# A change to a kernel

A Trainium2 kernel in raw Bass. Each change is traced through the code before it is run; then its result is given, and at the end why.

## The inputs

From the reference program:

~~~python
D_MODEL = 1024
BATCH = 1
SEQ = 256
DEPTH = 2
DEC_BATCH = 1
DEC_SEQ = 64
PAST_LEN = 512
CHUNK = 64
N_HEADS = 8
HEAD_DIM = 64
D_ATTN = N_HEADS * HEAD_DIM
IDX_HEADS = 8
IDX_DIM = 64
TOPK_MAX = 256
D_CONF = 512
CONF_WIDTH = 31
D_SC = 512
SC_WIDTH = 3
N_BRANCH = 3
D_BRANCH = 512
D_FF = 2816
N_EXPERTS = 8
TOP_K_EXPERTS = 2
D_FF_EXPERT = 1408
N_DENSE = (DEPTH + 1) // 2
N_MOE = DEPTH // 2
EPS = 1e-6
SPLIT_SIZES = (D_ATTN, HEAD_DIM, HEAD_DIM, IDX_HEADS * IDX_DIM, IDX_DIM, IDX_HEADS,
               2 * D_CONF, 3 * D_SC, N_BRANCH * D_MODEL)
D_IN = D_ATTN + 2 * HEAD_DIM + IDX_HEADS * IDX_DIM + IDX_DIM + IDX_HEADS + 2 * D_CONF + 3 * D_SC + N_BRANCH * D_MODEL
kernel_name = "streaming_hybrid_dsa_conformer_shortconv"
~~~

The reference program's inputs, by name, type and shape:

~~~text
x_prompt: float32 [1, 256, 1024]
x_sample: float32 [1, 64, 1024]
cache_k: float32 [2, 1, 512, 64]
cache_v: float32 [2, 1, 512, 64]
cache_idx_k: float32 [2, 1, 512, 64]
state_conv_conformer: float32 [2, 1, 30, 512]
state_conv_short: float32 [2, 1, 2, 512]
c_prompt: float32 [1, 1024]
c_sample: float32 [1, 1024]
w_ada: float32 [2, 1024, 6144]
b_ada: float32 [2, 6144]
g_norm_mix: float32 [2, 1024]
g_norm_ffn: float32 [2, 1024]
w_in: float32 [2, 1024, 6856]
w_dw_conf: float32 [2, 31, 512]
b_dw_conf: float32 [2, 512]
ln_conf_g: float32 [2, 512]
ln_conf_b: float32 [2, 512]
w_dw_short: float32 [2, 3, 512]
w_branch: float32 [2, 3, 512, 1024]
w_out: float32 [2, 1024, 1024]
w_ffn_in: float32 [1, 1024, 5632]
w_ffn_out: float32 [1, 2816, 1024]
w_router: float32 [1, 1024, 8]
b_router: float32 [1, 8]
w_exp_in: float32 [1, 8, 1024, 2816]
w_exp_out: float32 [1, 8, 1408, 1024]
g_final: float32 [1024]
~~~

## The kernel

This version passes the check below. Parts that the changes do not touch are left out, as marked.

~~~python
from contextlib import ExitStack
import numpy as np
import concourse.bass as bass
from concourse import mybir
F32 = mybir.dt.float32
F32R = mybir.dt.float32r
U32 = mybir.dt.uint32
I32 = mybir.dt.int32
ALU = mybir.AluOpType
ACT = mybir.ActivationFunctionType
AX = mybir.AxisListType.X
P = 128
D = 1024
DC = D // P
TP, TS = 256, 64
T = TP + TS
TW = T + TS
DEPTH = 2
# ... lines 19 to 26 left out
BC = DB // P
CW, SW = 31, 3
DFF, DFE, NE = 2816, 1408, 8
FC, EC = DFF // P, DFE // P
# ... lines 31 to 50 left out
SLOTS = 4
SLOT = 2 * DC * P
UNIT = SLOT
NP = (2 * T - NE) // P + NE
OUT_AT = (0, 1, 2, 3, 4, 5, 7, 9, EC)
CPP = 12 + len(OUT_AT) - 1
AHEAD = 4
GW = (512, 512, DFE - 1024)
# ... lines 59 to 70 stand in the diff
    def ada(l, m):
        nonlocal n
        for h in range(2):
            ring["ada", l, 2 * m + h] = n
            n += 1
    def chunk(stage, l, j):
        nonlocal n, q
        ring[stage, l, j], pair[stage, l, j] = n, q
        n, q = n + 1, q + 1
    for m in range(ADA_FIRST):
        ada(0, m)
# ... lines 82 to 94 stand in the diff
            chunk("gates", l, j)
        for stage in ("short", "attn", "conf", "out"):
            for j in range(4):
                chunk(stage, l, j)
        for stage in ("glu", "cxs", "short", "attn", "conf", "out"):
# ... lines 100 to 109 stand in the diff
            for k in range(CPP):
                chunk("moe", l, k)
    return ring, pair, tmp
def build(nc, x_prompt, x_sample, cache_k, cache_v, cache_idx_k, state_conv_conformer, state_conv_short,
# ... lines 114 to 117 left out
    ring_no, pair_no, tmp_before = plan()
    with ExitStack() as ctx:
        def sb(name, shape, dt=F32):
            return ctx.enter_context(nc.sbuf_tensor(name, shape, dt))
        def sem(name):
            return ctx.enter_context(nc.semaphore(name))
        xT = sb("xT", [P, DC, T])
        tok = sb("tok", [P, 3 * D])
        ring = sb("ring", [P, SLOTS, SLOT])
# ... lines 127 to 129 left out
        tmp = sb("tmp", [P, 2, 2, T])
# ... lines 131 to 163 left out
        def mb(name, shape, dt=F32):
            return mixer.enter_context(nc.sbuf_tensor(name, shape, dt))
# ... lines 166 to 185 left out
        hid_lo = dense.enter_context(nc.sbuf_tensor("hid_lo", [P, FC, T], F32R))
        hid_hi = dense.enter_context(nc.sbuf_tensor("hid_hi", [P, FC, T], F32R))
        h_hi = dense.enter_context(nc.sbuf_tensor("h_hi", [P, DC, T], F32R))
        h_lo = dense.enter_context(nc.sbuf_tensor("h_lo", [P, DC, T], F32R))
        wd_hi = dense.enter_context(nc.sbuf_tensor("wd_hi", [P, 2, UNIT], F32R))
        wd_lo = dense.enter_context(nc.sbuf_tensor("wd_lo", [P, 2, UNIT], F32R))
        dense.close()
        experts = ctx.enter_context(ExitStack())
        def eb(name, shape, dt=F32):
            return experts.enter_context(nc.sbuf_tensor(name, shape, dt))
# ... lines 196 to 229 left out
        attnT = iqT[:, :, 0:T]
        confT = qT
        shortT = u_short[:, :, :].rearrange("p a b -> p (a b)")[:, 0:BC * T].rearrange("p (a b) -> p a b", a=BC)
# ... lines 233 to 240 stand in the diff
        px = ctx.enter_context(nc.psum_tensor("px", [P, 512], F32))
        py = ctx.enter_context(nc.psum_tensor("py", [P, 512], F32))
        consts_ready = sem("consts_ready")
        w_full = [sem(f"w_full{i}") for i in range(SLOTS)]
        chunk_done = sem("chunk_done")
        slot_free = [sem(f"slot_free{i}") for i in range(SLOTS)]
        hi_ready = sem("hi_ready")
        lo_ready = sem("lo_ready")
        hl_ready = sem("hl_ready")
        xg_split = sem("xg_split")
        hidT_split = sem("hidT_split")
        pair_evac = sem("pair_evac")
        tmp_ready = sem("tmp_ready")
        tmp_free = sem("tmp_free")
        c_loaded = sem("c_loaded")
        c_tr = sem("c_tr")
        rows_loaded = [sem(f"rows_loaded{l}") for l in range(DEPTH)]
# ... lines 258 to 265 left out
        x_ready = sem("x_ready")
# ... lines 267 to 282 left out
        stored = sem("stored")
# ... lines 284 to 302 left out
        hid_ready = sem("hid_ready")
# ... lines 304 to 310 left out
        mods_added = sem("mods_added")
# ... lines 312 to 335 left out
        w3 = {"in": w_in.rearrange("l (c p) n -> l p c n", p=P),
# ... lines 337 to 343 left out
        def slot_view(slot, k, n):
            return ring[:, slot, 0:k * n].rearrange("p (k n) -> p k n", k=k)
        def segs(buf, off_p, off_s):
            return [(buf[..., off_p:off_p + TP], slice(0, TP)), (buf[..., off_s:off_s + TS], slice(TP, T))]
# ... lines 348 to 360 stand in the diff
        @block.sync
        def _(sp):
            def load(n, parts, it=None, fills=1):
                if it is not None:
                    sp.wait_ge(slot_free[n % SLOTS], it * fills + n // SLOTS)
                elif n >= SLOTS:
                    sp.wait_ge(slot_free[n % SLOTS], n // SLOTS)
                assert len(parts) == 2
                for dst, src in parts:
                    sp.dma_start(dst, src).then_inc(w_full[n % SLOTS], 16)
            def halves(v, src, k):
                return [(v[:, 0:k // 2], src[:, 0:k // 2]), (v[:, k // 2:k], src[:, k // 2:k])]
# ... lines 373 to 377 left out
            def ada_loads(l, m):
                for h in range(2):
                    n = ring_no["ada", l, 2 * m + h]
                    v = slot_view(n % SLOTS, 4, ADA_COLS)
                    load(n, halves(v, w3["ada"][l][:, 4 * h:4 * h + 4, ADA_COLS * m:ADA_COLS * (m + 1)], 4))
            sp.dma_start(x_tok[:, 0:2, :], x_prompt[0].rearrange("(t p) d -> p t d", p=P)).then_inc(x_loaded, 16)
            sp.dma_start(x_tok[0:TS, 2, :], x_sample[0]).then_inc(x_loaded, 16)
            for m in range(ADA_FIRST):
                ada_loads(0, m)
            for l in range(DEPTH):
                win = w3["in"][l]
                for i, c in enumerate((K0, IK0)):
# ... lines 390 to 397 stand in the diff
                            src = cache[lc, 0].rearrange("(k p) d -> p k d", p=P)
                            for r in range(2):
                                sp.dma_start(craw[:, lc, m, :, r * HD:(r + 1) * HD], src).then_inc(caches_loaded, 16)
# ... lines 401 to 411 left out
                for h, (stage, j) in enumerate(score_steps(l)):
                    n = ring_no[stage, l, j]
                    if stage == "qkv":
                        load(n, cols(n, win, Q0 + 2 * P * (j - 5)))
                    elif stage == "glu":
# ... lines 417 to 424 stand in the diff
                for j in range(12):
                    n = ring_no["gates", l, j]
                    load(n, cols(n, win, GATE0 + 2 * P * j))
                for stage, b in (("short", 2), ("attn", 0), ("conf", 1)):
                    for j in range(4):
                        n = ring_no[stage, l, j]
                        load(n, cols(n, w3["branch"][l, b], 2 * P * j, BC))
                for j in range(4):
# ... lines 433 to 447 stand in the diff
                    n0 = ring_no["moe", l, 0]
                    sp.wait_ge(passes_ready, 1)
                    total = sp.value_load(pass_i[0:1, NP + 1:NP + 2], min_val=5, max_val=NP)
                    fills = CPP // SLOTS
                    with sp.Fori(0, total) as p:
# ... lines 453 to 462 left out
                        for f, f1 in zip(OUT_AT, OUT_AT[1:]):
                            m = f1 - f
                            v = slot_view((n0 + k) % SLOTS, m, D)
                            src = wout_e[:, f:f + m, :]
# ... lines 467 to 506 left out
        def _(pe):
# ... lines 508 to 511 left out
            def w_wait(n, it=None):
                if it is None:
                    pe.wait_ge(w_full[n % SLOTS], 32 * (n // SLOTS + 1))
                else:
                    pe.wait_ge(w_full[n % SLOTS], it * 32 + 32 * (n // SLOTS + 1))
            def pair_wait(q):
                if q >= 2:
                    pe.wait_ge(pair_evac, q - 1)
            def pair_chunk(stage, l, j, rhs, k=DC, blocks=((0, P), (P, P)), each=None, width=2 * P):
                n, q = ring_no[stage, l, j], pair_no[stage, l, j]
                w_wait(n)
                pair_wait(q)
                v = slot_view(n % SLOTS, k, width)
                for b, (c0, m) in enumerate(blocks):
                    for i in range(k):
                        if each is not None and b == 0:
                            each(i)
                        ins = nc.tensor.matmul(mmp[0:m, 2 * (q % 2) + b, 0:T], v[:, i, c0:c0 + m], rhs(i),
                                               start=(i == 0), stop=(i == k - 1))
# ... lines 531 to 537 stand in the diff
                elif g >= 3:
                    pe.wait_ge(mods_added, g - 2)
                sums = ada_sums(l, m)
                for h in range(2):
                    n = ring_no["ada", l, 2 * m + h]
                    w_wait(n)
                    v = slot_view(n % SLOTS, 4, ADA_COLS)
                    for i in range(4):
                        for b in range(4):
                            ins = nc.tensor.matmul(sums[32 * b:32 * b + 32, :], c32[:, 4 * h + i, :],
                                                   v[:, i, P * b:P * (b + 1)], start=(h == 0 and i == 0),
                                                   stop=(h == 1 and i == 3))
                    ins.then_inc(chunk_done, 1)
            def ada_turn(l, m):
                g = ADA_PAIRS * l + m
                pe.wait_ge(mod_copied, g + 1)
                nc.tensor.transpose(ada_turned(l, m), modrow[:, g % 2, :], ident[:]).then_inc(mod_tr, 1)
# ... lines 555 to 561 left out
            def h_rhs(i):
# ... lines 563 to 609 left out
            ada_pair(0, 0)
            norm_sums(0)
            for m in range(1, ADA_FIRST):
                ada_pair(0, m)
                ada_turn(0, m - 1)
# ... lines 615 to 632 stand in the diff
                if l == 0:
                    pe.wait_ge(cache_copied, 7)
                for t in range(3):
                    bank = (lg[:, 0:512], lg[:, 512:1024], px)[t]
                    for dst, src, k in ((0, kT, P), (P, ikT, P), (2 * P, viwT, HD + NH)):
                        ins = nc.tensor.transpose(bank[:, dst:dst + k], src[0:k, t * P:(t + 1) * P], ident[0:k, 0:k])
                    ins.then_inc(kv_tr, 1)
                def score_head(h):
# ... lines 641 to 648 left out
                    nc.tensor.matmul(lg[:, 0:PAST], qs, ikTs[s, l, 0:PAST], start=True, stop=True)
                    nc.tensor.matmul(lg[:, PAST:NKS], qs, ikTs[s, l, PAST:NKS], start=True,
                                     stop=True).then_inc(sc_done, 1)
                for h, (stage, j) in enumerate(score_steps(l)):
# ... lines 653 to 666 stand in the diff
                                                  (u_short, US_P + TP - SH, SH), (u_short, US_S + TS - SH, SH))):
                    bank = (lg[:, 0:512], lg[:, 512:1024], px, py)[s]
                    for j in range(BC):
                        ins = nc.tensor.transpose(bank[0:w, j * P:(j + 1) * P], buf[:, j, c0:c0 + w], ident[:])
# ... lines 671 to 700 left out
                def values(u):
                    g = NUNITS * l + u
                    pe.wait_ge(pt_copied, g + 1)
                    if g:
                        pe.wait_ge(attn_copied, g)
                    for h in range(2):
                        s = slice(HD * h, HD * h + HD)
                        if u < 8:
                            nk = u // 4 + 1
                            ins = group(py[s, 0:P], [(kvtok[:, kc, 2 * P:2 * P + HD],
                                                      probT[:, u % 2, (h * nk + kc) * P:(h * nk + kc + 1) * P])
                                                     for kc in range(nk)])
                        else:
                            c = HD * h
                            prs = [(cv[:, l, kc, :], probT[:, u % 2, kc * P + c:kc * P + c + TS]) for kc in range(4)]
                            prs.append((kvtok[0:TS, 2, 2 * P:2 * P + HD], probT[0:TS, u % 2, 4 * P + c:4 * P + c + TS]))
                            ins = group(py[s, 0:TS], prs)
                    ins.then_inc(av_done, 1)
# ... lines 719 to 734 left out
                for j in range(4):
# ... lines 736 to 741 left out
                    if j == 1:
                        pe.wait_ge(ln_sq, l + 1)
                        group(py[:, 0:T], [(ones[:], hT[:, BC + c, :]) for c in range(BC)]).then_inc(ln_ss, 1)
                    pair_chunk("attn", l, j, lambda i: attnT[:, i, :], BC)
                for j in range(4):
                    pair_chunk("conf", l, j, lambda i: confT[:, i, :], BC,
                               each=(lambda i: pe.wait_ge(conf_ready, BC * l + i + 1)) if j == 0 else None)
                for j in range(4):
                    pair_chunk("out", l, j, lambda i: merged[:, i, :],
                               each=(lambda i: pe.wait_ge(merged_ready, 4 * l + i // 2 + 1)) if j == 0 else None)
                    if j >= 1:
# ... lines 753 to 787 stand in the diff
                            ada_pair(*ADA_AT_FFN[k])
                else:
                    for c in range(DC):
# ... lines 791 to 808 left out
                    rows = (P, P, TS)
# ... lines 810 to 831 left out
                    def hid_transposes(b):
                        bank = (px, py, px)[b]
                        for f in range(4 * b, min(4 * b + 4, EC)):
# ... lines 835 to 841 stand in the diff
                    n0 = ring_no["moe", l, 0]
                    with pe.Fori(0, total) as p:
                        def weights(k, rows_k, w):
                            pe.wait_ge(lo_ready, p * CPP + (S0 + k + 1))
                            return [x[:, k % AHEAD, 0:rows_k * w].rearrange("p (k n) -> p k n", k=rows_k)
                                    for x in (we_hi, we_lo)]
                        def three(bank, x_hi, x_lo, w_hi, w_lo, is_first, is_last):
                            nc.tensor.matmul(bank, x_hi, w_hi, start=is_first, stop=False)
                            nc.tensor.matmul(bank, x_hi, w_lo, start=False, stop=False)
                            return nc.tensor.matmul(bank, x_lo, w_hi, start=False, stop=is_last)
                        pe.wait_ge(xg_split, p + 1)
                        k = 0
                        for g, w in enumerate(GW):
                            for role in range(2):
                                bank = mmp[:, 2 * (g % 2) + role, 0:w]
# ... lines 857 to 861 left out
                                for r in range(0, DC, 4):
                                    hi, lo = weights(k, 4, w)
# ... lines 864 to 884 left out
                        for f0, f1 in zip(OUT_AT, OUT_AT[1:]):
                            hi, lo = weights(k, f1 - f0, D)
# ... lines 887 to 918 left out
        def _(act):
            copy = nc.scalar.copy
# ... lines 921 to 939 left out
            def ada_evac(l, m):
                g = ADA_PAIRS * l + m
                for h in range(2):
                    chunk_wait(ring_no["ada", l, 2 * m + h])
                if g >= 2:
                    act.wait_ge(mod_tr, g - 1)
                copy(modrow[:, g % 2, :], ada_sums(l, m)).then_inc(mod_copied, 1)
            def mods_bias(l, m):
                act.wait_ge(mod_tr, ADA_PAIRS * l + m + 1)
                for b in range(4):
                    j = 4 * m + b
                    ins = nc.scalar.activation(mods[:, l, j, :], ada_turned(l, m)[:, 32 * b:32 * b + 2], ACT.Identity,
                                               bias=vec[:, l, R_BADA + j:R_BADA + j + 1])
                ins.then_inc(mods_added, 1)
# ... lines 954 to 979 left out
            def to_tmp(stage, l, j, f0, f1, t, split=False):
# ... lines 981 to 984 left out
                nc.scalar.activation(tmp[:, t % 2, 1, :], pair(stage, l, j, 1), f1).then_inc(tmp_ready, 1)
                act.wait_ge(tmp_ready, t + 1)
                act.sem_inc(pair_evac, 1)
            for l in range(DEPTH):
# ... lines 989 to 992 left out
                if l == 0:
# ... lines 994 to 998 left out
                    act.dma_start(wr[:], w_router[0].rearrange("(c p) e -> p c e", p=P)).then_inc(router_loaded, 16)
                    act.dma_start(br[:], b_router[0:1, :]).then_inc(router_loaded, 16)
                    for m in range(1, ADA_FIRST):
# ... lines 1002 to 1023 stand in the diff
                if l:
                    act.wait_ge(stored, 16 * 10 * l)
                for t in range(3):
                    act.wait_ge(kv_tr, 3 * l + t + 1)
                    bank = (lg[:, 0:512], lg[:, 512:1024], px)[t]
                    copy(kvtok[:, t, :], bank[:, 0:328]).then_inc(kv_copied, 1)
                act.wait_ge(kv_copied, 3 * (l + 1))
                for dst_p, dst_s, c0 in ((pk, sk, 0), (pik, sik, P), (pv, sv, 2 * P)):
                    act.dma_start(dst_p[l, 0].rearrange("(t p) d -> p t d", p=P),
                                  kvtok[:, 0:2, c0:c0 + HD]).then_inc(stored, 16)
                    act.dma_start(dst_s[l, 0], kvtok[0:TS, 2, c0:c0 + HD]).then_inc(stored, 16)
# ... lines 1035 to 1042 left out
                for h, (stage, j) in enumerate(score_steps(l)):
                    if h < NH:
                        relu_head(h)
                    if stage == "qkv":
                        chunk_wait(ring_no[stage, l, j])
                        copy(qT[:, 2 * (j - 5), :], pair(stage, l, j, 0))
                        copy(qT[:, 2 * (j - 5) + 1, :], pair(stage, l, j, 1)).then_inc(pair_evac, 1)
# ... lines 1050 to 1059 stand in the diff
                    copy(bgate[:, 2 * j + 1, :], pair("bgate", l, j, 1)).then_inc(pair_evac, 1)
                for s, (w, dst) in enumerate(((CH, pconf), (CH, sconf), (SH, pshort), (SH, sshort))):
                    act.wait_ge(st_tr, 4 * l + s + 1)
                    bank = (lg[:, 0:512], lg[:, 512:1024], px, py)[s]
                    copy(st_out[0:w, s, :], bank[0:w, :]).then_inc(st_copied, 1)
                    act.wait_ge(st_copied, 4 * l + s + 1)
                    act.dma_start(dst[l, 0], st_out[0:w, s, :]).then_inc(stored, 16)
                def attn_copy(u):
                    act.wait_ge(av_done, NUNITS * l + u + 1)
                    if u < 8:
                        dst, src = attnT[:, u % 4, (u // 4) * P:(u // 4 + 1) * P], py[:, 0:P]
                    else:
                        dst, src = attnT[:, u - 8, TP:T], py[:, 0:TS]
                    copy(dst, src).then_inc(attn_copied, 1)
# ... lines 1074 to 1105 left out
                for j in range(12):
# ... lines 1107 to 1109 left out
                    nc.scalar.activation(gates[:, 2 * j + 1, :], pair("gates", l, j, 1),
                                         ACT.Sigmoid).then_inc(pair_evac, 1)
# ... lines 1112 to 1121 left out
                        nc.scalar.activation(std[:], var[:], ACT.Sqrt).then_inc(ln_std, 1)
                act.wait_ge(ln_n, l + 1)
                for c in range(BC):
                    ins = nc.scalar.activation(confT[:, c, :], hT[:, c, :], ACT.Silu,
# ... lines 1126 to 1132 stand in the diff
                        act.wait_ge(chunk_done, ring_no["ffn", l, k - 2] + 1)
                    copy(wd_hi[:, k % 2, 0:size], ring_flat(n, size)).then_inc(hi_ready, 1)
                for stage in ("conf", "out"):
                    for j in range(4):
                        if stage == "out" and j >= 1:
                            square(2 * l + 1, j - 1)
                        if stage == "out" and j == 3 and l % 2 == 0:
                            high(0)
                            high(1)
# ... lines 1142 to 1161 stand in the diff
                else:
                    norm(2 * l + 1, gain_of(1), shift_of(1), pairs=(3,))
                    act.wait_ge(rt_d, 1)
                    nc.scalar.activation(rsc[:, 3:6], rsc[:, 0:3], ACT.Exp).then_inc(rt_e, 1)
                    act.wait_ge(stored, 16 * 10 * DEPTH)
                    for b in range(6):
# ... lines 1168 to 1170 left out
                        copy(h_tok[0:m, t, g * 512:(g + 1) * 512], mmp[0:m, b % 4, :]).then_inc(ht_copied, 1)
                    act.wait_ge(passes_ready, 1)
                    total = act.value_load(pass_i[0:1, NP + 1:NP + 2], min_val=5, max_val=NP)
                    def gathered():
                        copy(xg_hi[:], lg[:, :].rearrange("p (c s) -> p c s", c=DC)).then_inc(xg_ready, 1)
                    def hid_copy(b):
# ... lines 1177 to 1183 stand in the diff
                        fills = CPP // SLOTS
                        n = n0 + kk
                        full = 32 * (n // SLOTS + 1) + (32 * fills if k >= CPP else 0)
                        if p is None:
                            act.wait_ge(w_full[n % SLOTS], full)
                        else:
                            act.wait_ge(w_full[n % SLOTS], p * (32 * fills) + full)
                            act.wait_ge(chunk_done, p * CPP + (n0 + k - AHEAD + 1))
                        copy(we_hi[:, k % AHEAD, 0:sizes[kk]], ring_flat(n, sizes[kk])).then_inc(hi_ready, 1)
# ... lines 1193 to 1197 left out
                    with act.Fori(0, total) as p:
                        for k in range(CPP):
                            act.wait_ge(chunk_done, p * CPP + (n0 + k + 1))
# ... lines 1201 to 1236 left out
        def _(dve):
            V = nc.vector
            steps = [0]
            def link(ins):
                steps[0] += 1
                ins.then_inc(dve_step, 1)
                dve.wait_ge(dve_step, steps[0])
            b = 0
            def pro(dst, src):
                nonlocal b
                dve.wait_ge(pro_tr, b + 1)
                if not isinstance(dst, list):
                    dst, src = [dst], [src]
# ... lines 1250 to 1283 left out
            def gains(l, w):
                r = (R_GMIX, R_GFFN)[w]
                link(V.tensor_scalar(gain[:, l, w, :, :], mods[:, l, 24 * w + 8:24 * w + 16, :], 1.0, None, ALU.add))
                link(V.tensor_tensor(gain[:, l, w, :, :], gain[:, l, w, :, :],
                                     vec[:, l, r:r + 8].unsqueeze(2).broadcast_to([P, DC, 2]), ALU.mult))
# ... lines 1289 to 1312 left out
            for l in range(DEPTH):
# ... lines 1314 to 1336 left out
                for a, z, k in score_areas:
                    for r in range(k // 8):
                        src = score if r == 0 else work
# ... lines 1340 to 1347 left out
                for w in range(SW):
                    for c in range(BC):
                        tap = vec[:, l, R_WSH + 4 * w + c:R_WSH + 4 * w + c + 1]
                        src = u_short[:, c, w:w + w_sh]
# ... lines 1352 to 1363 left out
                def conv_taps(count):
                    for w, c in taps[:count]:
                        tap = dwc[:, l, w * BC + c:w * BC + c + 1]
                        src = u_conf[:, c, w:w + w_cv]
# ... lines 1368 to 1418 left out
                for j in range(4):
                    if j == 0:
# ... lines 1421 to 1426 left out
                        dve.sem_inc(xc_ready, 1)
                    merge("attn", j, 0, False)
                    if j == 0:
                        dve.wait_ge(ln_ss, l + 1)
                        V.tensor_scalar(var[:], py[:, 0:T], 1.0 / DB, EPS, ALU.mult, ALU.add).then_inc(ln_ms, 1)
# ... lines 1432 to 1435 left out
                for j in range(4):
                    merge("conf", j, DC, False)
                    dve.sem_inc(merged_ready, 1)
                def add_to_x(j, src, which):
                    for s, ts in enumerate((slice(0, TP), slice(TP, T))):
                        ins = V.scalar_tensor_tensor(xT[:, j, ts], src[:, ts], mods[:, l, 24 * which + 16 + j, s:s + 1],
                                                     xT[:, j, ts], ALU.mult, ALU.add)
# ... lines 1443 to 1457 stand in the diff
                        low(1)
                    t = tmp_before["out", l] + j
                    dve.wait_ge(tmp_ready, t + 1)
                    add_to_x(2 * j, tmp[:, t % 2, 0, :], 0)
                    add_to_x(2 * j + 1, tmp[:, t % 2, 1, :], 0).then_inc(tmp_free, 1)
                    dve.wait_ge(tmp_free, t + 1)
                    dve.sem_inc(x_ready, 1)
                if l % 2 == 0:
                    norm(2 * l + 1)
                    for c in range(DC):
                        dve.wait_ge(h_ready, DC * (2 * l + 1) + c + 1)
# ... lines 1469 to 1475 stand in the diff
                            V.tensor_tensor(hidf[:, k % 2, :], tmp[:, t % 2, 0, :], tmp[:, t % 2, 1, :],
                                            ALU.mult).then_inc(tmp_free, 1)
                            dve.wait_ge(tmp_free, t + 1)
                            V.tensor_copy(hid_hi[:, k, :], hidf[:, k % 2, :]).then_inc(hid_step, 1)
# ... lines 1480 to 1499 stand in the diff
                    link(V.memset(small[:], 0.0))
                    link(V.memset(rsc[:], 0.0))
                    for t in range(3):
                        m = P if t < 2 else TS
                        link(V.tensor_copy(rl[0:m, t, :], px[0:m, t * NE:(t + 1) * NE]))
# ... lines 1505 to 1508 left out
                    dve.sem_inc(rt_d, 1)
# ... lines 1510 to 1561 left out
                    dve.sem_inc(tables_ready, 1)
# ... lines 1563 to 1570 left out
                    V.memset(y[:], 0.0).then_inc(yslot_ready, 1)
                    dve.wait_ge(acc_zeroed, 1)
                    def add_scattered(c, done):
# ... lines 1574 to 1580 stand in the diff
                        count = S0 + k + 1
                        dve.wait_ge(hi_ready, count if p is None else p * CPP + count)
                        V.tensor_tensor(we_lo[:, u, 0:size], ring[:, (n0 + k % CPP) % SLOTS, 0:size],
                                        we_hi[:, u, 0:size].bitcast(F32), ALU.subtract).then_inc(lo_ready, 1)
                        dve.wait_ge(lo_ready, count if p is None else p * CPP + count)
                        dve.sem_inc(slot_free[(n0 + k % CPP) % SLOTS], 1)
# ... lines 1587 to 1659 left out
~~~

## The check

Each version is built for the chip and then run in the instruction-level simulator with its race detector on. The run must end, and the outputs must be finite and agree with the reference within bounds. A version can fail by a data race, a semaphore race, a deadlock, NaN or inf, wrong values, a read of memory that it has not written, or a refusal by the build. The simulator fills memory that was never written with NaN and refuses most reads of bytes that still belong to an earlier tile. The race detector takes semaphore waits and drains, with what follows from them, as order. Queue order serves between TensorE's matmuls and transposes, except in the row-tile case below; on another engine it does not order a compute instruction's write after an earlier compute instruction's read, whatever the distance. It also counts as data races, when nothing orders them, two engines on one PSUM bank and 32-partition quadrant, reads included; two matmuls from different row tiles of one tiling mode into one bank and quadrant; and two Pool instructions in which different Q7 cores both read or both write the same 16 partitions, the cores being counted from each operand's start partition. A wait on an engine's compute instruction covers its earlier compute instructions. Most reads of SBUF or PSUM bytes last written under another tensor's name are refused, padding included.

## Change 1, to the kernel above

~~~diff
--- before.py
+++ after.py
@@ -59,12 +59,15 @@
 NUNITS = 12
 ADA_COLS = 512
 ADA_FIRST = 4
-ADA_AT_QKV = {1: 4}
-ADA_AT_HEAD = {0: 5, 2: 6, 4: 7, 6: 8, 8: 9}
+ADA_AT_QKV = ({1: 4}, {1: 6})
+ADA_AT_HEAD = ({0: 5, 2: 6, 4: 7, 6: 8, 8: 9}, {0: 7, 2: 8, 4: 9, 6: 10, 8: 11})
 ADA_LATE = 10
 ADA_PAIRS = 12
-ADA_AT_FFN = {1: (0, 10), 3: (0, 11), 6: (1, 0), 8: (1, 1), 11: (1, 2), 13: (1, 3), 16: (1, 4), 18: (1, 5),
-              21: (1, 6), 23: (1, 7), 26: (1, 8), 28: (1, 9), 31: (1, 10), 33: (1, 11)}
+ADA_AHEAD = 6
+OUT_ROWS = (0, 4, 8, 12, 16, 20, FC)
+NOUT = len(OUT_ROWS) - 1
+NFFN = FC + 2 * NOUT
+ADA_AT_FFN = {1: (0, 10), 4: (0, 11), 7: (1, 0), 10: (1, 1), 13: (1, 2), 16: (1, 3), 19: (1, 4), 21: (1, 5)}
 def plan():
     ring, pair, tmp = {}, {}, {}
     n, q, t = 0, 0, 0
@@ -82,13 +85,13 @@
     for l in range(DEPTH):
         for j in range(5):
             chunk("qkv", l, j)
-            if l == 0 and j in ADA_AT_QKV:
-                ada(0, ADA_AT_QKV[j])
+            if j in ADA_AT_QKV[l]:
+                ada(l, ADA_AT_QKV[l][j])
         order = [("qkv", 5), ("qkv", 6)] + [("glu", j) for j in range(4)] + [("cxs", j) for j in range(4)]
         for h, (stage, j) in enumerate(order):
             chunk(stage, l, j)
-            if l == 0 and h in ADA_AT_HEAD:
-                ada(0, ADA_AT_HEAD[h])
+            if h in ADA_AT_HEAD[l]:
+                ada(l, ADA_AT_HEAD[l][h])
         for j in range(2):
             chunk("bgate", l, j)
         for j in range(12):
@@ -100,10 +103,14 @@
             tmp[stage, l] = t
             t += 4
         if l % 2 == 0:
-            tmp["ffn_in", l], tmp["ffn_out", l] = t, t + FC
-            t += FC + DC
-            for k in range(FC + 2 * DC):
-                chunk("ffn", l, k)
+            tmp["ffn_in", l] = t
+            t += FC
+            for k in range(NFFN):
+                if k < FC:
+                    chunk("ffn", l, k)
+                else:
+                    ring["ffn", l, k] = n
+                    n += 1
                 if k in ADA_AT_FFN:
                     ada(*ADA_AT_FFN[k])
         else:
@@ -233,8 +240,9 @@
         rel = merged[:, :, :].rearrange("p a b -> p (a b)")[:, 0:1920].rearrange("p (a b) -> p a b", a=2)
         sq_mix = wide[:, 0:DC, :]
         sq_end = ring[:, :, :].rearrange("p a b -> p (a b)")[:, 0:DC * T].rearrange("p (a b) -> p a b", a=DC)
+        sq_tok = tok[:, 0:DC * T].rearrange("p (a b) -> p a b", a=DC)
         def sq(k):
-            return sq_end if k == 2 * DEPTH else sq_mix
+            return sq_end if k == 2 * DEPTH else sq_tok if k == 2 else sq_mix
         acc = merged
         mmp = ctx.enter_context(nc.psum_tensor("mmp", [P, 4, 512], F32))
         lg = ctx.enter_context(nc.psum_tensor("lg", [P, 1024], F32))
@@ -348,13 +356,20 @@
         def ada_bank(l, m):
             if l == 0 and m < ADA_FIRST:
                 return (lg[:, 0:512], lg[:, 512:1024], px)[m % 3]
-            if l == 0 and m < ADA_LATE:
+            if (ADA_FIRST if l == 0 else ADA_AHEAD) <= m < (ADA_LATE if l == 0 else ADA_PAIRS):
                 return px
             return (lg[:, 0:512], lg[:, 512:1024], px, py)[m % 4]
         def ada_sums(l, m):
             return ada_bank(l, m)[:, 0:P]
         def ada_turned(l, m):
             return ada_bank(l, m)[:, P:2 * P]
+        def out_bank(h, c):
+            return (mmp[:, c, :], (lg[:, 0:512], lg[:, 512:1024], px, py)[c])[h][:, 0:T]
+        def ffn_size(k):
+            if k < FC:
+                return SLOT
+            r = (k - FC) % NOUT
+            return 4 * P * (OUT_ROWS[r + 1] - OUT_ROWS[r])
         def score_steps(l):
             return [("qkv", 5), ("qkv", 6)] + [("glu", j) for j in range(4)] + [("cxs", j) for j in range(4)]
         block = ctx.enter_context(nc.Block())
@@ -390,8 +405,8 @@
                     n = ring_no["qkv", l, i]
                     v = slot_view(n % SLOTS, DC, P)
                     load(n, [(v[:, :, r * HD:(r + 1) * HD], win[:, :, c:c + HD]) for r in range(2)])
-                    if l == 0 and i in ADA_AT_QKV:
-                        ada_loads(0, ADA_AT_QKV[i])
+                    if i in ADA_AT_QKV[l]:
+                        ada_loads(l, ADA_AT_QKV[l][i])
                 if l == 0:
                     for lc in range(DEPTH):
                         for m, cache in enumerate((cache_k, cache_idx_k)):
@@ -417,8 +432,8 @@
                         load(n, two_blocks(n, win, GLU0 + P * j, GLU0 + DB + P * j))
                     else:
                         load(n, two_blocks(n, win, SC0 + DB + P * j, SC0 + 2 * DB + P * j))
-                    if l == 0 and h in ADA_AT_HEAD:
-                        ada_loads(0, ADA_AT_HEAD[h])
+                    if h in ADA_AT_HEAD[l]:
+                        ada_loads(l, ADA_AT_HEAD[l][h])
                 for j in range(2):
                     n = ring_no["bgate", l, j]
                     load(n, cols(n, win, SC0 + 2 * P * j))
@@ -433,15 +448,15 @@
                     n = ring_no["out", l, j]
                     load(n, cols(n, w3["out"][l], 2 * P * j))
                 if l % 2 == 0:
-                    for k in range(FC + 2 * DC):
+                    for k in range(NFFN):
                         n = ring_no["ffn", l, k]
                         if k < FC:
                             load(n, two_blocks(n, w3["ffn_in"][l // 2], P * k, DFF + P * k))
                         else:
-                            o, h = (k - FC) // 2, (k - FC) % 2
-                            v = slot_view(n % SLOTS, EC, P)
-                            src = w3["ffn_out"][l // 2][:, h * EC:(h + 1) * EC, P * o:P * (o + 1)]
-                            load(n, [(v[:, 0:6], src[:, 0:6]), (v[:, 6:EC], src[:, 6:EC])])
+                            h, r = (k - FC) // NOUT, (k - FC) % NOUT
+                            r0, r1 = OUT_ROWS[r], OUT_ROWS[r + 1]
+                            src = w3["ffn_out"][l // 2][:, r0:r1, 4 * P * h:4 * P * (h + 1)]
+                            load(n, halves(slot_view(n % SLOTS, r1 - r0, 4 * P), src, r1 - r0))
                         if k in ADA_AT_FFN:
                             ada_loads(*ADA_AT_FFN[k])
                 else:
@@ -531,7 +546,9 @@
                 ins.then_inc(chunk_done, 1)
             def ada_pair(l, m):
                 g = ADA_PAIRS * l + m
-                if g >= ADA_LATE:
+                if g >= ADA_PAIRS + ADA_AHEAD:
+                    pe.wait_ge(mods_added, g)
+                elif g >= ADA_LATE:
                     pe.wait_ge(mods_added, g - 1)
                 elif g >= ADA_FIRST:
                     pe.wait_ge(mods_added, g)
@@ -615,18 +632,15 @@
             ada_turn(0, ADA_FIRST - 1)
             for l in range(DEPTH):
                 if l:
-                    pe.wait_ge(mods_added, DEPTH * ADA_PAIRS)
                     norm_sums(2 * l)
                 pair_chunk("qkv", l, 0, h_rhs, blocks=((0, P),), width=P, each=h_each(2 * l))
                 pair_chunk("qkv", l, 1, h_rhs, blocks=((0, P),), width=P)
+                ada_pair(l, ADA_AT_QKV[l][1])
+                pair_chunk("qkv", l, 2, h_rhs)
+                ada_turn(l, ADA_AT_QKV[l][1])
+                pair_chunk("qkv", l, 3, h_rhs)
+                pe.wait_ge(mods_added, ADA_PAIRS * l + ADA_AT_QKV[l][1] + 1)
                 if l == 0:
-                    ada_pair(0, ADA_AT_QKV[1])
-                pair_chunk("qkv", l, 2, h_rhs)
-                if l == 0:
-                    ada_turn(0, ADA_AT_QKV[1])
-                pair_chunk("qkv", l, 3, h_rhs)
-                if l == 0:
-                    pe.wait_ge(mods_added, ADA_AT_QKV[1] + 1)
                     cache_transposes()
                 pair_chunk("qkv", l, 4, h_rhs, blocks=((0, HD + NH),))
                 pe.wait_ge(pair_evac, pair_no["qkv", l, 4] + 1)
@@ -653,14 +667,13 @@
                     if h < NH:
                         score_head(h)
                     pair_chunk(stage, l, j, h_rhs)
-                    if l == 0 and h - 1 in ADA_AT_HEAD:
-                        ada_turn(0, ADA_AT_HEAD[h - 1])
-                    if l == 0 and h in ADA_AT_HEAD:
-                        ada_pair(0, ADA_AT_HEAD[h])
+                    if h - 1 in ADA_AT_HEAD[l]:
+                        ada_turn(l, ADA_AT_HEAD[l][h - 1])
+                    if h in ADA_AT_HEAD[l]:
+                        ada_pair(l, ADA_AT_HEAD[l][h])
                 for j in range(2):
                     pair_chunk("bgate", l, j, h_rhs)
-                if l == 0:
-                    pe.wait_ge(mods_added, max(ADA_AT_HEAD.values()) + 1)
+                pe.wait_ge(mods_added, ADA_PAIRS * l + max(ADA_AT_HEAD[l].values()) + 1)
                 pe.wait_ge(u_ready, 8 * (l + 1))
                 pe.wait_ge(rel_ready, 8 * (l + 1))
                 for s, (buf, c0, w) in enumerate(((u_conf, UC_P + TP - CH, CH), (u_conf, UC_S + TS - CH, CH),
@@ -753,35 +766,42 @@
                         norm_sums(2 * l + 1, (2 * j - 2, 2 * j - 1))
                 norm_sums(2 * l + 1, (DC - 2, DC - 1))
                 if l % 2 == 0:
-                    def split_chunk(k, x_hi, x_lo, rows, blocks, bank, first_k=0, last_k=None, each=None):
+                    def split_weights(k, rows, width):
                         pe.wait_ge(lo_ready, k + 1)
-                        pair_wait(pair_no["ffn", l, k])
-                        width = P * blocks
-                        hi, lo = (w[:, k % 2, 0:rows * width].rearrange("p (k n) -> p k n", k=rows)
-                                  for w in (wd_hi, wd_lo))
-                        for b in range(blocks):
-                            out = mmp[:, bank + b, 0:T]
-                            for i in range(rows):
-                                if each is not None and b == 0:
-                                    each(i)
+                        return [w[:, k % 2, 0:rows * width].rearrange("p (k n) -> p k n", k=rows)
+                                for w in (wd_hi, wd_lo)]
+                    def three(out, hi, lo, x_hi, x_lo, is_first, is_last):
+                        nc.tensor.matmul(out, hi, x_hi, start=is_first, stop=False)
+                        nc.tensor.matmul(out, hi, x_lo, start=False, stop=False)
+                        return nc.tensor.matmul(out, lo, x_hi, start=False, stop=is_last)
+                    for k in range(NFFN):
+                        if k < FC:
+                            hi, lo = split_weights(k, DC, 2 * P)
+                            pair_wait(pair_no["ffn", l, k])
+                            for b in range(2):
+                                out = mmp[:, 2 * (pair_no["ffn", l, k] % 2) + b, 0:T]
                                 c = slice(b * P, (b + 1) * P)
-                                nc.tensor.matmul(out, hi[:, i, c], x_hi(i), start=(i + first_k == 0), stop=False)
-                                nc.tensor.matmul(out, hi[:, i, c], x_lo(i), start=False, stop=False)
-                                ins = nc.tensor.matmul(out, lo[:, i, c], x_hi(i), start=False,
-                                                       stop=(i + first_k == (last_k or rows - 1)))
+                                for i in range(DC):
+                                    if k == 0 and b == 0:
+                                        pe.wait_ge(hl_ready, i + 1)
+                                    ins = three(out, hi[:, i, c], lo[:, i, c], h_hi[:, i, :], h_lo[:, i, :], i == 0,
+                                                i == DC - 1)
+                        else:
+                            h, r = (k - FC) // NOUT, (k - FC) % NOUT
+                            r0, r1 = OUT_ROWS[r], OUT_ROWS[r + 1]
+                            if k == FC:
+                                pe.wait_ge(pair_evac, pair_no["ffn", l, FC - 1] + 1)
+                            if k == FC + NOUT:
+                                pe.wait_ge(mods_added, ADA_PAIRS + ADA_AHEAD)
+                            hi, lo = split_weights(k, r1 - r0, 4 * P)
+                            if h == 0:
+                                pe.wait_ge(hid_ready, r1)
+                            for f in range(r0, r1):
+                                for b in range(4):
+                                    c = slice(b * P, (b + 1) * P)
+                                    ins = three(out_bank(h, b), hi[:, f - r0, c], lo[:, f - r0, c], hid_hi[:, f, :],
+                                                hid_lo[:, f, :], f == 0, f == FC - 1)
                         ins.then_inc(chunk_done, 1)
-                    q0 = pair_no["ffn", l, FC]
-                    for k in range(FC + 2 * DC):
-                        if k < FC:
-                            split_chunk(k, lambda i: h_hi[:, i, :], lambda i: h_lo[:, i, :], DC, 2,
-                                        2 * (pair_no["ffn", l, k] % 2),
-                                        each=(lambda i: pe.wait_ge(hl_ready, i + 1)) if k == 0 else None)
-                        else:
-                            o, h = (k - FC) // 2, (k - FC) % 2
-                            if k - FC < 2:
-                                pe.wait_ge(hid_ready, FC if h else EC)
-                            split_chunk(k, lambda i: hid_hi[:, h * EC + i, :], lambda i: hid_lo[:, h * EC + i, :],
-                                        EC, 1, 2 * ((o + q0) % 2), h * EC, FC - 1)
                         if k - 1 in ADA_AT_FFN:
                             ada_turn(*ADA_AT_FFN[k - 1])
                         if k in ADA_AT_FFN:
@@ -835,7 +855,7 @@
                             ins = nc.tensor.transpose(bank[:, (f % 4) * P:(f % 4 + 1) * P],
                                                       hid_tok[:, f * P:(f + 1) * P], ident[:])
                         ins.then_inc(hid_tr, 1)
-                    S0 = FC + 2 * DC
+                    S0 = NFFN
                     pe.wait_ge(ht_copied, 6)
                     pe.wait_ge(s_ready, 1)
                     gather(range(DC))
@@ -1002,22 +1022,22 @@
                         ada_evac(0, m)
                     norm_scale(0, gain_of(0), shift_of(0))
                 else:
+                    act.wait_ge(stored, 16 * 10 * l)
                     norm(2 * l, gain_of(0), shift_of(0))
                 for j, (dst, dst_s) in enumerate(((kT, kTs), (ikT, ikTs))):
                     chunk_wait(ring_no["qkv", l, j])
                     copy(dst[:, 0:T], pair("qkv", l, j, 0))
                     copy(dst[:, T:TW], pair("qkv", l, j, 0)[:, TP:T])
                     copy(dst_s[:, l, PAST:NKS], pair("qkv", l, j, 0)[:, TP:T]).then_inc(pair_evac, 1)
-                if l == 0:
-                    ada_evac(0, ADA_AT_QKV[1])
+                ada_evac(l, ADA_AT_QKV[l][1])
                 for j in range(2):
                     chunk_wait(ring_no["qkv", l, 2 + j])
                     for b in range(2):
                         copy(iqT[:, 2 * j + b, 0:T], pair("qkv", l, 2 + j, b))
                         ins = copy(iqT[:, 2 * j + b, T:TW], pair("qkv", l, 2 + j, b)[:, TP:T])
                     ins.then_inc(pair_evac, 1)
-                    if l == 0 and j == 0:
-                        mods_bias(0, ADA_AT_QKV[1])
+                    if j == 0:
+                        mods_bias(l, ADA_AT_QKV[l][1])
                 chunk_wait(ring_no["qkv", l, 4])
                 copy(viwT[0:HD + NH, 0:T], pair("qkv", l, 4, 0, HD + NH))
                 copy(viwT[0:HD + NH, T:TW], pair("qkv", l, 4, 0, HD + NH)[:, TP:T]).then_inc(pair_evac, 1)
@@ -1050,10 +1070,10 @@
                     else:
                         to_tmp(stage, l, j, ACT.Copy, ACT.Sigmoid if stage == "glu" else ACT.Copy,
                                tmp_before[stage, l] + j)
-                    if l == 0 and h in ADA_AT_HEAD:
-                        ada_evac(0, ADA_AT_HEAD[h])
-                    if l == 0 and h - 1 in ADA_AT_HEAD:
-                        mods_bias(0, ADA_AT_HEAD[h - 1])
+                    if h in ADA_AT_HEAD[l]:
+                        ada_evac(l, ADA_AT_HEAD[l][h])
+                    if h - 1 in ADA_AT_HEAD[l]:
+                        mods_bias(l, ADA_AT_HEAD[l][h - 1])
                 for j in range(2):
                     chunk_wait(ring_no["bgate", l, j])
                     copy(bgate[:, 2 * j, :], pair("bgate", l, j, 0))
@@ -1126,7 +1146,7 @@
                                                scale=vec[:, l, R_LNG + c:R_LNG + c + 1],
                                                bias=vec[:, l, R_LNB + c:R_LNB + c + 1]).then_inc(conf_ready, 1)
                 def high(k):
-                    size = SLOT if k < FC else EC * P
+                    size = ffn_size(k)
                     n = ring_no["ffn", l, k]
                     act.wait_ge(w_full[n % SLOTS], 32 * (n // SLOTS + 1))
                     if k >= 2:
@@ -1142,20 +1162,10 @@
                         to_tmp(stage, l, j, ACT.Copy, ACT.Copy, tmp_before[stage, l] + j)
                 if l % 2 == 0:
                     norm(2 * l + 1, gain_of(1), shift_of(1), pairs=(3,))
-                    q0 = pair_no["ffn", l, FC]
-                    for k in range(FC + 2 * DC):
+                    for k in range(NFFN):
                         if k < FC:
                             to_tmp("ffn", l, k, ACT.Silu, ACT.Copy, tmp_before["ffn_in", l] + k, split=True)
-                        else:
-                            o, h = (k - FC) // 2, (k - FC) % 2
-                            act.wait_ge(chunk_done, ring_no["ffn", l, k] + 1)
-                            if h:
-                                t = tmp_before["ffn_out", l] + o
-                                act.wait_ge(tmp_free, t - 1)
-                                copy(tmp[:, t % 2, 0, :], mmp[:, 2 * ((o + q0) % 2), 0:T]).then_inc(tmp_ready, 1)
-                                act.wait_ge(tmp_ready, t + 1)
-                            act.sem_inc(pair_evac, 1)
-                        if k + 2 < FC + 2 * DC:
+                        if k + 2 < NFFN:
                             high(k + 2)
                         if k in ADA_AT_FFN:
                             ada_evac(*ADA_AT_FFN[k])
@@ -1177,7 +1187,7 @@
                         w = min(4, EC - 4 * b)
                         copy(hidT_hi[:, 4 * b:4 * b + w, :],
                              (px, py, px)[b][:, 0:w * P].rearrange("p (f s) -> p f s", f=w)).then_inc(hidT_ready, 1)
-                    n0, S0 = ring_no["moe", l, 0], FC + 2 * DC
+                    n0, S0 = ring_no["moe", l, 0], NFFN
                     sizes = [4 * w for w in GW for _ in range(4)] + [(b - a) * D for a, b in zip(OUT_AT, OUT_AT[1:])]
                     def high(k, p=None):
                         kk = k % CPP
@@ -1443,15 +1453,14 @@
                     return ins
                 def low(k):
                     n = ring_no["ffn", l, k]
-                    size = SLOT if k < FC else EC * P
+                    size = ffn_size(k)
                     dve.wait_ge(hi_ready, k + 1)
                     V.tensor_tensor(wd_lo[:, k % 2, 0:size], ring[:, n % SLOTS, 0:size],
                                     wd_hi[:, k % 2, 0:size].bitcast(F32), ALU.subtract).then_inc(lo_ready, 1)
                     dve.wait_ge(lo_ready, k + 1)
                     dve.sem_inc(slot_free[n % SLOTS], 1)
-                if l == 0:
-                    dve.wait_ge(mods_added, ADA_LATE)
-                    gains(0, 1)
+                dve.wait_ge(mods_added, (ADA_LATE, DEPTH * ADA_PAIRS)[l])
+                gains(l, 1)
                 for j in range(4):
                     if j == 3 and l % 2 == 0:
                         low(0)
@@ -1469,7 +1478,7 @@
                         link(V.tensor_copy(h_hi[:, c, :], hT[:, c, :]))
                         V.tensor_tensor(h_lo[:, c, :], hT[:, c, :], h_hi[:, c, :].bitcast(F32),
                                         ALU.subtract).then_inc(hl_ready, 1)
-                    for k in range(FC + 2 * DC):
+                    for k in range(NFFN):
                         if k < FC:
                             t = tmp_before["ffn_in", l] + k
                             dve.wait_ge(tmp_ready, t + 1)
@@ -1480,20 +1489,19 @@
                             dve.wait_ge(hid_step, k + 1)
                             V.tensor_tensor(hid_lo[:, k, :], hidf[:, k % 2, :], hid_hi[:, k, :].bitcast(F32),
                                             ALU.subtract).then_inc(hid_ready, 1)
-                        elif k % 2 != FC % 2:
-                            o = (k - FC) // 2
-                            t = tmp_before["ffn_out", l] + o
-                            dve.wait_ge(tmp_ready, t + 1)
-                            add_to_x(o, tmp[:, t % 2, 0, :], 1).then_inc(tmp_free, 1)
-                            if o % 2:
-                                dve.wait_ge(tmp_free, t + 1)
-                                dve.sem_inc(x_ready, 1)
-                        if k + 2 < FC + 2 * DC:
+                        elif (k - FC) % NOUT == NOUT - 1:
+                            h = (k - FC) // NOUT
+                            dve.wait_ge(chunk_done, ring_no["ffn", l, k] + 1)
+                            for b in range(4):
+                                ins = add_to_x(4 * h + b, out_bank(h, b), 1)
+                                if b % 2:
+                                    link(ins)
+                                    dve.sem_inc(x_ready, 1)
+                        if k + 2 < NFFN:
                             low(k + 2)
                         if k - 2 in ADA_AT_FFN:
                             mods_add(*ADA_AT_FFN[k - 2])
                     gains(1, 0)
-                    gains(1, 1)
                 else:
                     norm(2 * l + 1)
                     dve.wait_ge(rt_done, 1)
@@ -1574,7 +1582,7 @@
                         bank = (lg[:, 0:T], lg[:, 512:512 + T], px[:, 0:T], py[:, 0:T])[c % 4]
                         dve.wait_ge(sc2_done, done + (c + 1))
                         V.tensor_tensor(acc[:, c, :], acc[:, c, :], bank, ALU.add).then_inc(sc2_added, 1)
-                    n0, S0 = ring_no["moe", l, 0], FC + 2 * DC
+                    n0, S0 = ring_no["moe", l, 0], NFFN
                     sizes = [4 * w for w in GW for _ in range(4)] + [(b - a) * D for a, b in zip(OUT_AT, OUT_AT[1:])]
                     def low(k, p=None):
                         size, u = sizes[k % CPP], k % AHEAD
~~~

### Trace

1. Hunks in order.
- Constants: `ADA_AT_QKV` and `ADA_AT_HEAD` become per-layer. `ADA_AT_FFN` keeps eight groups. New: `OUT_ROWS`, NOUT=6, NFFN=22+12=34.
- `plan`: ada groups in both layers. FFN chunks from k=22 take a ring number but no pair number, and `tmp["ffn_out"]` goes.
- `sq(2)` moves from `wide` to `tok[:, 0:2560]`.
- `ada_bank`: (1,6) to (1,11) use px. New `out_bank`: h=0 uses mmp 0..3, h=1 uses lg0, lg1, px, py. New `ffn_size`.
- SP loads: new order and new shapes.
- PE: `ada_pair` wait for g>=18. `wait_ge(mods_added, DEPTH * ADA_PAIRS)` before `norm_sums(2 * l)` is removed. Ada work added in layer 1, FFN loop rewritten.
- MoE: S0=NFFN on PE, ACT and DVE.
- ACT: `stored` wait before norm(2), ada work in layer 1, `ffn_out` evacuation removed.
- DVE: `gains(l, 1)` moved into the mixer, and `add_to_x` reads PSUM directly.

2. Ring shapes. The steps of `OUT_ROWS` are 4,4,4,4,4,2. Four rows give 4*512=2048 elements, which equals SLOT and UNIT. The last piece is 2*512=1024, and `halves` gives 1+1 rows, so two parts satisfy `assert len(parts) == 2`. `ffn_size(27)` is 512*2=1024, the size PE views. Column 512h+128b corresponds to output block 4h+b, as in `add_to_x(4 * h + b, ...)`. The values line up.

3. Slots. Around the end of stage one, the ring offsets are k19:0, ada:1,2, k20:3, k21:4, ada:5,6, k22:7, k23:8. On ACT, high(22) runs at k=20 and needs slot 7%4=3, last held by k20, whose `low(20)` came earlier. high(23) needs the slot of k21, freed by `low(21)`. Does any load need a slot that only a later step frees? At the dense spot it does not.

4. mmp hand-over. With q=pair number, the pairs of k=20 and 21 occupy all four mmp banks. At k=22 PE waits `pair_evac, pair_no["ffn", l, FC - 1] + 1`, so both are evacuated before out_bank(0,·) starts. Column b starts at f=0 and stops at f=21, one group per bank, with 320 columns fitting the 512-column bank. `hid_ready >= r1` covers rows 0..r1-1 for h=0, and h=1 needs nothing new.

5. Ada groups in the FFN. (0,10) is px at k=1, (0,11) py at k=4, (1,0) lg0 at 7, (1,1) lg1 at 10, (1,2) px at 13, (1,3) py at 16, (1,4) lg0 at 19, (1,5) lg1 at 21. PE turns (1,5) at k=22 and DVE runs `mods_add` at k=23. Before h=1, at k=28, PE waits mods_added >= 18, which is g=17 finished. DVE reaches k=23 without needing k=28, so there is no cycle. The banks lg0, lg1, px, py are free when h=1 starts.

6. DVE evacuation, h=0. At k=27 DVE waits for chunk_done of k=27 and reads mmp 0..3 while PE writes lg/px/py, so the banks differ. Each instruction takes one PSUM tensor input plus xT in SBUF, which is legal. Gates for blocks 0..7 sit at mods 40..47, groups m=10 and 11, whose `mods_add` ran at DVE k=3 and k=6. x_ready rises after b=1 and after b=3, each behind `link`. The next writer of mmp is qkv of layer 1, behind `h_each(2)`, which follows the norm's sums and statistics.

7. DVE evacuation, h=1. At k=33 DVE waits for the last chunk_done and then reads lg0, lg1 (x_ready), px, py (x_ready). Who writes those banks next? PE, after k=33, has only `if l: norm_sums(2 * l)` ahead. The removed line `pe.wait_ge(mods_added, DEPTH * ADA_PAIRS)` was the only printed wait before it. No wait on the DVE reads of px or py was added at that point.

8. Which bank does `norm_sums` write? Its body is left out. Printed evidence: at the start `norm_sums(0)` runs with ada groups rotating over `(lg[:, 0:512], lg[:, 512:1024], px)[m % 3]`, sparing py. Calls `norm_sums(2 * l + 1, (2 * j - 2, 2 * j - 1))` interleave with "out" pair chunks that cycle through all of mmp. That points to py. The old wait for every ada group, the last being (1,11) in py, fits too.

9. Can the first norm matmul start before DVE has read py? Squares for norm 2 come per pair of blocks, and x_ready for blocks 0..3 rises already at k=27, with ACT needing no h=1 result. The new `act.wait_ge(stored, 160)` concerns layer-0 stores (6+4=10 DMAs), not DVE. So squares of blocks 0..3 can be ready during h=1. If the sums wait block by block, as the piecewise calls suggest, block 0's matmul with start writes py directly behind chunk k=33. DVE meanwhile is in lg0, on its way to py. Only the last squares depend on the final x_ready, which comes too late for the first matmul. The Trainium skill's PSUM page says a TensorE write against a VectorE read on one bank and quadrant is a collision; queue order on PE orders nothing against DVE. No printed line closes this.

10. `sq_tok`. Why move the squares? `wide` appears to share space with the dense buffers still read in h=1, and squares of blocks 0..3 now come early. This supports the early start in step 9. In tok, layer-0 stores are covered by `stored` >= 160. The name `tok` stays the same if its views are used, but the definitions of kvtok and st_out are left out.

11. Layer-1 ada groups. (1,6) into px waits for mods_added >= 18, and it follows qkv 0 and 1, hence h_each(2), hence all x_ready, so px is read by then. The kv transposes into px follow `mods_added >= 19`. Groups (1,7) to (1,11) wait for mods_added >= g, with one group at a time in px. bgate is followed by a wait for 24. DVE waits for 24 before `gains(1, 1)`, and ACT has issued all `mods_bias` by then. `gains(1, 0)` needs groups 2 and 3, finished in layer 0. These close.

12. MoE counts: hi_ready and lo_ready rise by 34 in the dense layer, and S0=34 on all three engines. CPP=20 is a multiple of 4. Consistent.

13. Weighing. Sizes, counters, slots and the layer-1 ada groups hold. What remains is DVE reading out_bank(1,3)=py while the next norm's sums may begin in py with no ordering, after the guarding wait was taken out. The bank and the per-block waits are inferred from printed uses, so some doubt stays. The forecast is a data race on PSUM at the start of layer 1.

Verdict before the run: it fails with a data race (chance of passing: 27 in 100).

### Result

The version failed with a data race.

~~~text
PsumBankConflict: PSUM bank conflict (core 0): DVE READ(py) and the earlier PE WRITE(py) both use PSUM bank 7, partitions 0-31, and nothing orders them: the earlier instruction is PE instruction #3068 and engine DVE is only synchronized with PE instructions through #3064.
Prior Instruction I-4383 :  PE Matmult out=[dt.float32@py_set:[[512, 128], [1, 320]]] in=[dt.float32@tok_set+960:[[3072, 128], [1, 320]], dt.float32@ones_set:[[128, 128], [1, 128]]] start_tensor_calc=False stop_tensor_calc=False tile_size=(128, 128) tile_position=(0, 0) 
Current Instruction I-8902 : DVE TensorScalarPtr out=[dt.float32@xT_set+2240:[[2560, 128], [1, 256]]] in=[dt.float32@py_set:[[512, 128], [1, 256]], dt.float32@mods_set+94:[[192, 128], [1, 1]], dt.float32@xT_set+2240:[[2560, 128], [1, 256]]] op0=AluOpType.mult reverse0=False op1=AluOpType.add reverse1=False apply_transpose=False is_tensor_scalar_addr=False is_scalar_tensor_tensor=True is_tensor_tensor_scan=False negate_second_output=False 
~~~

## Trying a fix

Step 9 found this fault. PE #3068 is the sum of block 3, `tok_set+960`, into `py`; DVE, covered only through #3064, reads `py` for block 7, `xT_set+2240`. PE needs a completion count for the h=1 bank reads; a semaphore of its own needs no left-out `x_ready` offset.

~~~diff
--- before.py
+++ after.py
@@ -273,4 +273,5 @@
         cache_copied = sem("cache_copied")
         x_ready = sem("x_ready")
+        ffn_banks_read = sem("ffn_banks_read")
         sq_ready = sem("sq_ready")
         sum_ready = sem("sum_ready")
@@ -633,4 +634,5 @@
             for l in range(DEPTH):
                 if l:
+                    pe.wait_ge(ffn_banks_read, 2 * l)
                     norm_sums(2 * l)
                 pair_chunk("qkv", l, 0, h_rhs, blocks=((0, P),), width=P, each=h_each(2 * l))
@@ -1498,4 +1500,5 @@
                                     link(ins)
                                     dve.sem_inc(x_ready, 1)
+                            dve.sem_inc(ffn_banks_read, 1)
                         if k + 2 < NFFN:
                             low(k + 2)
~~~

DVE raises `ffn_banks_read` once per half, after the `link` of b=3, which covers all four banks. PE waits for 2 before `norm_sums(2)`, so every sum into `py` follows the reads. DVE then needs only chunks up to k=33, already issued, so no cycle arises, and one semaphore is added. The remaining risk is a fault hidden behind this one, in the use of `tok` for squares or in the layer-1 ada groups; steps 10 and 11 make that less likely. Chance of passing: 83 in 100.

The patched version passed the check.

The run confirms that the three new lines close the conflict and that no further fault stops this version; it was not run on a chip. The patch cures the fault: PE now really waits. As `py` is read last, little order is added beyond need. It gives up the overlap of the first sums with the h=1 reads. Another place is a PE wait on `x_ready`, whose starting count rests on left-out lines.

## Why change 1 failed

The rule that decides the case is that a TensorE write and a VectorE read of one bank and quadrant need ordering; it is in the message and on the Trainium skill's PSUM page. PE's queue order says nothing about DVE.

The passing kernel evacuated the FFN output from `mmp` through ACT into `tmp`, so DVE had no such read of `py`. A chip would be harmed by a collision error with wrong reads, or by overwritten sums.

The trace in hindsight. Steps 7 to 9 decided it: DVE reads `py` last while early squares release the norm sums.

Step 9 is false in "with ACT needing no h=1 result": `high(30)` to `high(33)` stand before that norm on ACT and wait for `chunk_done` of k=28 to 31. The squares can still precede the end of k=33, so its conclusion stands.

Step 13 misleads in "after the guarding wait was taken out". `mods_added` >= 24 counted ada groups, the last of them in `py`; the old output reads were of `tmp`, so it was not there to guard an output read of a bank. With groups (1,6) to (1,11) now issued after `norm_sums(2)`, keeping it would have blocked PE.

Step 8 guessed `py` from printed uses, and step 9 guessed the per-block waits. The message confirms `py`, and shows block 3's matmul with no order against the read for block 7. It also confirms that the squares are read under the name `tok`. Step 10's placement of `wide` stays an inference. The other counts hold on recount: 34 chunks, CPP 20, gates 40 to 47. The patched version passed with those parts unchanged.

To carry over. When an accumulator's evacuation moves to another engine or bank, find the next access to each bank by another engine, here a TensorE write, and the wait that covers the last read. Check especially whether partial readiness signals let that access start before the evacuation ends.
